# Hybrid SSD and retention block with gated MLP and final norm

A Trainium2 kernel in Tile, and a series of changes to it. Each change is traced through the code, then its result is given.

The kernel handles 1024 tokens in two halves of 512. Every projection is a `Block` whose steps load a weight slab, divide it into a high and a low float32r part, and accumulate three matmul products per step into each of four PSUM banks that `evac` drains. Work of other stages (convolution, rotary embedding, `ssd_pieces`, `ret_pieces`, norms) is hooked between steps with `at` and `spread`, and its matmuls and transposes use the three `"M"` banks, while most blocks use the five `"L"` banks. Intermediate results pass through DRAM tiles such as `zD`, `mixD` and `x2D`, and SBUF tags are reused through rings such as `W`. Tile orders accesses to shared tiles and slots, and `tc.keep_in_program_order` keeps the tensor-engine work in the order of the code.

## The inputs

The reference program's inputs, by name, type and shape:

~~~text
x: float32 [1, 1024, 1024]
norm1_w: float32 [1, 1024]
w_in: float32 [1, 1024, 5648]
conv_w: float32 [1, 4, 1536]
conv_b: float32 [1, 1536]
dt_bias: float32 [1, 16]
a_log: float32 [1, 16]
d_skip: float32 [1, 16]
ssd_norm_w: float32 [1, 1024]
ret_norm_w: float32 [1, 1024]
w_out: float32 [1, 2048, 1024]
norm2_w: float32 [1, 1024]
w_gate: float32 [1, 1024, 2816]
w_up: float32 [1, 1024, 2816]
w_down: float32 [1, 2816, 1024]
final_norm_w: float32 [1024]
~~~

## The kernel

This version passes the check below.

~~~python
from contextlib import ExitStack
import numpy as np
import concourse.bass as bass
import concourse.tile as tile
from concourse import mybir
from concourse._compat import with_exitstack
F32 = mybir.dt.float32
F32R = mybir.dt.float32r
I32 = mybir.dt.int32
AF = mybir.ActivationFunctionType
ALU = mybir.AluOpType
PSUM = bass.MemoryType.PSUM
DRAM = bass.MemoryType.DRAM
P = 128
DM = 1024
SEQ = 1024
TH = 512
NT = TH // P
DFF = 2816
NF = DFF // P
SH, SP_, SG = 16, 64, 2
RH, RD = 8, 64
EPS = 1e-6
C_Z, C_X, C_DT, C_Q, C_K, C_V, C_G = 0, 1024, 2560, 2576, 3088, 3600, 4624
NXB = 12
_o = np.cumsum([0, 128, 128, 128, RH * 128, 8 * 32, 8 * 32, RH, RH, 4])
K_ID, K_TRI, K_SUF, K_RM, K_COS, K_SIN, K_QD, K_KD, K_GC, K_N = [int(v) for v in _o]
def _constants():
    f = np.float32
    c = np.zeros((P, K_N), f)
    i = np.arange(P)
    c[:, K_ID:K_ID + P] = np.eye(P)
    c[:, K_TRI:K_TRI + P] = i[:, None] <= i[None, :]
    c[:, K_SUF:K_SUF + P] = i[:, None] > i[None, :]
    lg = np.log1p(-np.exp2(-5.0 - np.arange(RH)))
    rm = np.exp(-(i[:, None] + 1.0) * lg[None, :]) * RD ** -0.5
    m = (i[:, None] <= i[None, :]).astype(np.float64)
    rm = rm[:, [0, 2, 4, 6, 1, 3, 5, 7]]
    c[:, K_RM:K_RM + RH * P] = (rm[:, :, None] * m[:, None, :]).reshape(P, -1)
    inv = f(10000.0) ** (-np.arange(32, dtype=f) / f(32))
    ang = (np.arange(SEQ, dtype=f)[:, None] * inv[None, :]).astype(np.float64)
    for k0, fn in ((K_COS, np.cos), (K_SIN, np.sin)):
        c[:, k0:k0 + 256] = fn(ang).reshape(8, P, 32).transpose(1, 0, 2).reshape(P, 256)
    c[:, K_QD:K_QD + RH] = np.exp((i[:, None] + 1.0) * lg[None, :])
    c[:, K_KD:K_KD + RH] = np.exp((P - 1.0 - i[:, None]) * lg[None, :]) * RD ** -0.5
    for p in range(4):
        c[:64, K_GC + p] = np.exp(P * lg[2 * p])
        c[64:, K_GC + p] = np.exp(P * lg[2 * p + 1])
    return c
_CONST = _constants()
@with_exitstack
def block_kernel(ctx: ExitStack, tc: tile.TileContext, x, norm1_w, w_in, conv_w, conv_b,
                 dt_bias, a_log, d_skip, ssd_norm_w, ret_norm_w, w_out, norm2_w, w_gate,
                 w_up, w_down, final_norm_w, consts, out):
    nc = tc.nc
    x, w_in, conv_w, w_out = x[0], w_in[0], conv_w[0], w_out[0]
    w_gate, w_up, w_down, out = w_gate[0], w_up[0], w_down[0], out[0]
    sb = ctx.enter_context(tc.tile_pool(name="sb", bufs=1))
    psum = ctx.enter_context(tc.tile_pool(name="psum", bufs=1, space=PSUM))
    dram = ctx.enter_context(tc.tile_pool(name="dram", bufs=1, space=DRAM))
    uid = [0]
    def T(shape, tag, dt=F32, bufs=1):
        uid[0] += 1
        return sb.tile(list(shape), dt, tag=tag, name=f"{tag}_{uid[0]}", bufs=bufs)
    def bank(tag):
        uid[0] += 1
        return psum.tile([P, 512], F32, tag=tag, name=f"{tag}_{uid[0]}", bufs={"L": 5, "M": 3}[tag])
    def dt_(shape, tag, dt=F32):
        return dram.tile(list(shape), dt, tag=tag, name=tag)
    tt, stt, ts = nc.vector.tensor_tensor, nc.vector.scalar_tensor_tensor, nc.vector.tensor_scalar
    act = nc.scalar.activation
    kc = T([P, K_N], "kc")
    rows = T([76, P], "rows")
    nc.sync.dma_start(kc[:, :K_RM], consts[:, :K_RM])
    for r0, n, src in ((0, 8, norm1_w[0].rearrange("(k p) -> k p", p=P)),
                       (8, 8, norm2_w[0].rearrange("(k p) -> k p", p=P)),
                       (16, 48, conv_w.rearrange("j (k p) -> (j k) p", p=P)),
                       (64, 12, conv_b[0].rearrange("(k p) -> k p", p=P))):
        nc.scalar.dma_start(rows[r0:r0 + n, :], src)
    ident = kc[:, K_ID:K_ID + P]
    tri = kc[:, K_TRI:K_TRI + P]
    hb = T([P, 3 * SH], "hb")
    ones = T([P, P], "ones")
    nc.gpsimd.memset(ones, 1.0)
    wbs = T([P, DM], "wb0")
    wbr = T([P, DM], "wb1")
    def load_small():
        nc.sync.dma_start(kc[:, K_RM:], consts[:, K_RM:])
        for j, src in enumerate((dt_bias, a_log, d_skip)):
            nc.scalar.dma_start(hb[:, j * SH:(j + 1) * SH], src[0].partition_broadcast(P))
        act(hb[:, SH:2 * SH], hb[:, SH:2 * SH], AF.Exp)
        ts(hb[:, SH:2 * SH], hb[:, SH:2 * SH], -1.0, None, op0=ALU.mult)
        nc.scalar.dma_start(wbs, ssd_norm_w[0].partition_broadcast(P))
        nc.scalar.dma_start(wbr, ret_norm_w[0].partition_broadcast(P))
        ts(wbr, wbr, 0.5, None, op0=ALU.mult)
    dtb = hb[:, 0:SH]
    aneg = hb[:, SH:2 * SH]
    dsk = hb[:, 2 * SH:3 * SH]
    cols = T([P, 76], "cols")
    def make_cols():
        b = bank("M")
        tc.keep_in_program_order(nc.tensor.transpose(b[:, :76], rows, ident[:76, :76]))
        act(cols[:, 0:16], b[:, 0:16], AF.Copy)
        act(cols[:, 16:76], b[:, 16:76], AF.Copy, scale=0.5)
    halo = T([P, NXB, 3], "halo")
    nc.gpsimd.memset(halo, 0.0)
    S = T([P, SG, 512], "S")
    RS = T([P, 4, P], "RS")
    zD = [[dt_([P, DM], f"zD{h}{c}") for c in range(NT)] for h in range(2)]
    vD = [[dt_([P, DM], f"vD{h}{c}") for c in range(NT)] for h in range(2)]
    gD = [[dt_([P, DM], f"gD{h}{c}") for c in range(NT)] for h in range(2)]
    mixD = [[dt_([8, P, TH], f"mixD{h}{s}") for s in range(2)] for h in range(2)]
    rD = [dt_([NT * SH, P], f"rD{h}") for h in range(2)]
    x2D = [[dt_([P, DM], f"x2D{h}{c}") for c in range(NT)] for h in range(2)]
    def mm(o, a, b, start=True, stop=True):
        tc.keep_in_program_order(nc.tensor.matmul(o, a, b, start=start, stop=stop))
    def tr(o, a):
        tc.keep_in_program_order(nc.tensor.transpose(o, a, ident))
    def copy(i, o, a):
        if i % 2:
            nc.vector.tensor_copy(o, a)
        else:
            act(o, a, AF.Copy)
    def rsqrt(dst, src, scale, eps, n):
        w = T([P, 3, 16], "nw", bufs=3)
        v, t, i = w[:, 0, :n], w[:, 1, :n], w[:, 2, :n]
        ts(v, src, scale, eps, op0=ALU.mult, op1=ALU.add)
        ts(i.bitcast(I32), v.bitcast(I32), 1, None, op0=ALU.logical_shift_right)
        ts(dst.bitcast(I32), i.bitcast(I32), -1.0, 1597463007.0, op0=ALU.mult, op1=ALU.add)
        ts(v, v, -0.5, None, op0=ALU.mult)
        for _ in range(3):
            tt(t, dst, v, op=ALU.mult)
            tt(t, t, dst, op=ALU.mult)
            stt(dst, t, 1.5, dst, op0=ALU.add, op1=ALU.mult)
    def split(pair, src):
        act(pair[:, 0], src, AF.Copy)
        tt(pair[:, 1], src, pair[:, 0].bitcast(F32), op=ALU.subtract)
    def sumsq(dst, src):
        act(T([P, 512], "u", bufs=2), src, AF.Square, accum_out=dst)
    steps = []
    hooks = {}
    def at(i, f):
        hooks.setdefault(i, []).append(f)
    def spread(fs, a, b):
        for j, f in enumerate(fs):
            at(a + (b - a) * j // max(1, len(fs) - 1), f)
    class Block:
        def __init__(self, cm, lhs, srcs, begin, extra=None, pool="L", hold=None):
            self.cm, self.lhs, self.srcs, self.begin, self.extra = cm, lhs, srcs, begin, extra
            self.n = sum(n for _, _, n in srcs)
            self.K = srcs[0][0].shape[0] // P
            self.pool, self.hold = pool, hold
            self.first = len(steps)
            self.raw, self.pair = {}, {}
            steps.extend((self, k) for k in range(self.K))
            self.last = len(steps) - 1
        def load(self, k):
            raw = T([P, 512], "wr", bufs=5)
            o = 0
            for w, c0, n in self.srcs:
                nc.sync.dma_start(raw[:, o:o + n], w[k * P:(k + 1) * P, c0:c0 + n])
                o += n
            self.raw[k] = raw
        def divide(self, k):
            raw, n = self.raw.pop(k), self.n
            if self.hold is not None:
                pair = T([P, 2, 512], self.hold[k], F32R)
            else:
                pair = T([P, 2, 512], "wp", F32R, bufs=3)
            act(pair[:, 0, :n], raw[:, :n], AF.Copy)
            tt(pair[:, 1, :n], raw[:, :n], pair[:, 0, :n].bitcast(F32), op=ALU.subtract)
            self.pair[k] = pair
            if self.extra is not None:
                self.extra(k)
        def three(self, ps, j, k, wp):
            n, a = self.n, self.lhs()[k]
            s = slice(j * P, (j + 1) * P)
            st, sp = k == 0, k == self.K - 1
            if self.cm:
                mm(ps, wp[:, 0, s], a[:, 0, :], st, False)
                mm(ps, wp[:, 0, s], a[:, 1, :], False, False)
                mm(ps, wp[:, 1, s], a[:, 0, :], False, sp)
            else:
                mm(ps[:, :n], a[:, 0, s], wp[:, 0, :n], st, False)
                mm(ps[:, :n], a[:, 0, s], wp[:, 1, :n], False, False)
                mm(ps[:, :n], a[:, 1, s], wp[:, 0, :n], False, sp)
        def run(self, k):
            if k == 0:
                self.evac = self.begin(self)
                self.ps = [bank(self.pool) if self.pool else next(any_bank) for _ in range(4)]
            wp = self.pair.pop(k)
            for j in range(4):
                self.three(self.ps[j], j, k, wp)
                if k == self.K - 1:
                    self.evac(j, self.ps)
    def banks():
        while True:
            for t in "LLLLLMMM":
                yield bank(t)
    any_bank = banks()
    def run_all(lo, hi):
        for i in range(lo, hi):
            while issued[0] < min(i + 5, len(steps)):
                b, k = steps[issued[0]]
                b.load(k)
                issued[0] += 1
            while divided[0] < min(i + 3, len(steps)):
                b, k = steps[divided[0]]
                b.divide(k)
                divided[0] += 1
            b, k = steps[i]
            b.run(k)
            for f in hooks.get(i, []):
                f()
    issued, divided = [0], [0]
    def norm_pieces(get, wcol, tags, res):
        st = {}
        def scale():
            xt, ssq = get()
            rs = T([P, NT], "rs", bufs=2)
            tt(rs, ssq[:, :, 0], ssq[:, :, 1], op=ALU.add)
            rsqrt(rs, rs, 1.0 / DM, EPS, NT)
            for t in range(NT):
                ts(xt[t], xt[t], rs[:, t:t + 1], None, op0=ALU.mult)
            st["x"] = xt
        def one(k):
            def f():
                b = bank("M")
                for t in range(NT):
                    tr(b[:, t * P:(t + 1) * P], st["x"][t][:, k * P:(k + 1) * P])
                hp = T([P, 2, TH], tags[k], F32R)
                w = cols[:, wcol + k:wcol + k + 1]
                act(hp[:, 0, :], b, AF.Copy, scale=w)
                stt(hp[:, 1, :], b, w, hp[:, 0, :].bitcast(F32), op0=ALU.mult, op1=ALU.subtract)
                res.append(hp)
            return f
        return scale, [one(k) for k in range(8)]
    def load_x(h):
        xt = []
        ssq = T([P, NT, 2], "ssq2", bufs=2)
        for t in range(NT):
            a = T([P, DM], f"x{t}")
            nc.sync.dma_start(a, x[h * TH + t * P:h * TH + (t + 1) * P, :])
            for b in range(2):
                sumsq(ssq[:, t, b:b + 1], a[:, b * 512:(b + 1) * 512])
            xt.append(a)
        return xt, ssq
    H = [{"hT": []}, {"hT": []}]
    def xbc_block(h, b):
        d = H[h]
        def conv(c, u, dst):
            def f():
                w = [cols[:, 16 + q * NXB + c:16 + q * NXB + c + 1] for q in range(4)]
                act(dst, u[:, 3:], AF.Identity, scale=w[3], bias=cols[:, 64 + c:65 + c])
                for q in range(3):
                    stt(dst, u[:, q:q + TH], w[q], dst, op0=ALU.mult, op1=ALU.add)
                t = T([P, TH], "u", bufs=2)
                act(t, dst, AF.Tanh)
                stt(dst, t, 1.0, dst, op0=ALU.add, op1=ALU.mult)
            return f
        def begin(blk):
            d.setdefault("xbc", [])
            d["xbc"] += [T([P, 2, TH], f"m{2 * b}"), T([P, 2, TH], f"m{2 * b + 1}")]
            us = {}
            def evac(j, ps):
                c = 4 * b + j
                if j % 2 == 0:
                    us[j // 2] = T([P, 2, TH + 3], f"m{14 + j // 2}")
                u = us[j // 2][:, j % 2, :]
                nc.gpsimd.tensor_copy(u[:, :3], halo[:, c, :])
                copy(j, u[:, 3:], ps[j])
                if h == 0:
                    nc.gpsimd.tensor_copy(halo[:, c, :], u[:, TH:])
                at(blk.last + 1 + 2 * j, conv(c, u, d["xbc"][c // 2][:, c % 2, :]))
            return evac
        return Block(True, lambda: d["hT"], [(w_in, C_X + 512 * b, 512)], begin)
    def spill_block(h, c0, b, dst, hold=None):
        def begin(blk):
            st = {}
            def evac(t, ps):
                if t % 2 == 0:
                    st[t // 2] = T([P, 2, 512], f"x{6 + t // 2}")
                s = st[t // 2][:, t % 2, :]
                copy(t, s, ps[t])
                nc.sync.dma_start(dst[t][:, b * 512:(b + 1) * 512], s)
            return evac
        return Block(False, lambda: H[h]["hT"], [(w_in, c0 + 512 * b, 512)], begin, hold=hold)
    def qk_block(h, b):
        d = H[h]
        c0, n = ((C_DT, 272), (C_Q + 256, 384), (C_K + 128, 384))[b]
        q0, nq, k0, nk = ((0, 4, 0, 0), (4, 4, 0, 2), (0, 0, 2, 6))[b]
        nh = nq + nk
        np_, p0 = nh // 2, (0, 2, 5)[b]
        def v(a):
            return a.rearrange("p (h j d) -> p h j d", j=2, d=32)
        def begin(blk):
            if b == 0:
                d["qk"] = T([P, 8, TH], "qk")
                d["ktok"] = T([P, NT, RH * RD], "ktok")
                d["dtr"] = T([P, NT, SH], "dtr", bufs=2)
            ev, rr = {}, {}
            def rope(t):
                def f():
                    g = h * NT + t
                    ab = T([P, 2, 512], "m14")
                    A, B = ab[:, 0, :nh * RD], ab[:, 1, :nh * RD]
                    if t % 2 == 0:
                        rr["r"] = T([P, 2, 512], "m15")
                    r = rr["r"][:, t % 2, :]
                    rr[t] = r
                    def bc(k):
                        return kc[:, k + 32 * g:k + 32 * g + 32].unsqueeze(1).unsqueeze(1) \
                            .to_broadcast([P, nh, 2, 32])
                    en = v(ev[t // 2][:, t % 2, :nh * RD])
                    tt(v(A), en, bc(K_COS), op=ALU.mult)
                    tt(v(B), en, bc(K_SIN), op=ALU.mult)
                    ro = v(r[:, :nh * RD])
                    tt(ro[:, :, 0, :], v(A)[:, :, 0, :], v(B)[:, :, 1, :], op=ALU.subtract)
                    tt(ro[:, :, 1, :], v(B)[:, :, 0, :], v(A)[:, :, 1, :], op=ALU.add)
                    if nk:
                        nc.gpsimd.tensor_tensor(
                            d["ktok"][:, t, k0 * RD:(k0 + nk) * RD].rearrange(
                                "p (h d) -> p h d", d=RD),
                            r[:, nq * RD:nh * RD].rearrange("p (h d) -> p h d", d=RD),
                            kc[:, K_KD + k0:K_KD + k0 + nk].unsqueeze(2).to_broadcast([P, nk, RD]),
                            op=ALU.mult)
                return f
            def turn(t):
                def f():
                    m = bank("M")
                    for j in range(np_):
                        tr(m[:, j * P:(j + 1) * P], rr[t][:, j * P:(j + 1) * P])
                    act(d["qk"][:, p0:p0 + np_, t * P:(t + 1) * P],
                        m[:, :np_ * P].rearrange("p (j q) -> p j q", q=P), AF.Copy)
                return f
            def evac(t, pss):
                ps = pss[t]
                o = 16 if b == 0 else 0
                if b == 0:
                    tt(d["dtr"][:, t, :], ps[:, :SH], dtb, op=ALU.add)
                if t % 2 == 0:
                    ev[t // 2] = T([P, 2, 512], f"x{6 + t // 2}")
                e = ev[t // 2][:, t % 2, :]
                if nq:
                    tt(e[:, :nq * RD].rearrange("p (h d) -> p h d", d=RD),
                       ps[:, o:o + nq * RD].rearrange("p (h d) -> p h d", d=RD),
                       kc[:, K_QD + q0:K_QD + q0 + nq].unsqueeze(2).to_broadcast([P, nq, RD]),
                       op=ALU.mult)
                if nk:
                    act(e[:, nq * RD:nh * RD], ps[:, o + nq * RD:o + nh * RD], AF.Copy)
                at(blk.last + 1 + 2 * t, rope(t))
                at(blk.last + 3 + 2 * t - t // 3, turn(t))
            return evac
        return Block(False, lambda: d["hT"], [(w_in, c0, n)], begin)
    def dt_stage(h):
        d = H[h]
        n = NT * SH
        w = T([P, 7, n], "dtw")
        xr = d["dtr"].rearrange("p c h -> p (c h)")
        u, s, s2, q, dA = (w[:, j, :] for j in range(5))
        dt, dte = w[:, 5, :], w[:, 6, :]
        act(u, xr, AF.Abs)
        act(u, u, AF.Exp, scale=-1.0)
        ts(s, u, 2.0, None, op0=ALU.add)
        nc.vector.reciprocal(s, s)
        tt(s, s, u, op=ALU.mult)
        tt(s2, s, s, op=ALU.mult)
        ts(q, s2, 1.0 / 17, None, op0=ALU.mult)
        for m in (15, 13, 11, 9, 7, 5, 3):
            stt(q, q, 1.0 / m, s2, op0=ALU.add, op1=ALU.mult)
        stt(q, q, 1.0, s, op0=ALU.add, op1=ALU.mult)
        ts(u, xr, 0.0, None, op0=ALU.max)
        stt(dt, q, 2.0, u, op0=ALU.mult, op1=ALU.add)
        tt(dA.rearrange("p (c h) -> p c h", h=SH), dt.rearrange("p (c h) -> p c h", h=SH),
           aneg.unsqueeze(1).to_broadcast([P, NT, SH]), op=ALU.mult)
        d["dt"], d["dte"], d["dA"] = dt, dte, dA
    def cs_stage(h):
        d = H[h]
        n = NT * SH
        dA = d["dA"]
        b = bank("M")
        mm(b[:, 0:n], tri, dA)
        mm(b[:, n:2 * n], kc[:, K_SUF:K_SUF + P], dA)
        mm(b[:, 2 * n:3 * n], ones, dA)
        mm(b[:n, 3 * n:3 * n + P], dA, tri)
        a = T([n, P], "at")
        nc.vector.tensor_copy(a, b[:n, 3 * n:3 * n + P])
        nc.sync.dma_start(rD[h], a)
        ex = T([P, 4, n], "ex", bufs=2)
        nc.vector.tensor_copy(ex[:, 0, :], b[:, :n])
        act(ex[:, 1:4, :], b[:, :3 * n].rearrange("p (j n) -> p j n", n=n), AF.Exp)
        tt(d["dte"], d["dt"], ex[:, 2, :], op=ALU.mult)
        d["ex"] = ex
    def hbc(a, c, g, n=SP_):
        o = c * SH + g * 8
        return a[:, o:o + 8].unsqueeze(2).to_broadcast([P, 8, n])
    def v8(a, n=SP_):
        return a.rearrange("p (h d) -> p h d", d=n)
    def ring(tags):
        i = [0]
        def W(shape):
            i[0] += 1
            return T(shape, tags[(i[0] - 1) % len(tags)])
        return W
    def ssd_pieces(h, W):
        d = H[h]
        st = {}
        def s1(c, g):
            def f():
                ex, xbc = d["ex"], d["xbc"]
                cs = slice(c * P, (c + 1) * P)
                r0 = c * SH + g * 8
                E = W([P, 8, P])
                nc.sync.dma_start(E, rD[h][r0:r0 + 8, :].partition_broadcast(P))
                if g == 0:
                    z = T([P, DM], f"x{4 + c % 2}")
                    nc.sync.dma_start(z, zD[h][c])
                    tz = W([P, DM])
                    act(tz, z, AF.Tanh, scale=0.5)
                    stt(z, tz, 1.0, z, op0=ALU.add, op1=ALU.mult)
                    st[c] = z, T([P, 2], "ss", bufs=2)
                bT, cT = xbc[4][:, g, cs], xbc[5][:, g, cs]
                bc = bank("M")
                tr(bc[:, :P], bT)
                mm(bc[:, P:2 * P], bT, cT)
                b2 = W([P, 1024])
                btok, cbm, xdte = b2[:, 0:P], b2[:, P:2 * P], b2[:, 512:1024]
                act(btok, bc[:, :P], AF.Copy)
                tt(cbm, bc[:, P:2 * P], tri, op=ALU.mult)
                xp = bank("M")
                for j in range(4):
                    ch = 4 * g + j
                    tr(xp[:, j * P:(j + 1) * P], xbc[ch // 2][:, ch % 2, cs])
                xw = W([P, 2, 512])
                xd, xdt = xw[:, 0, :], xw[:, 1, :]
                tt(v8(xdt), v8(xp), hbc(d["dt"], c, g), op=ALU.mult)
                tt(v8(xdte), v8(xp), hbc(d["dte"], c, g), op=ALU.mult)
                tt(v8(xd), v8(xp), dsk[:, g * 8:g * 8 + 8].unsqueeze(2)
                   .to_broadcast([P, 8, SP_]), op=ALU.mult)
                for q in range(8):
                    ts(E[:, q, :], E[:, q, :], ex[:, 0, r0 + q:r0 + q + 1], 0.0,
                       op0=ALU.subtract, op1=ALU.min)
                act(E, E, AF.Exp)
                tt(E, E, cbm.unsqueeze(1).to_broadcast([P, 8, P]), op=ALU.mult)
                st[c, g] = E, btok, xdte, xd, xdt, cT
            return f
        def s2(c, g):
            def f():
                ex = d["ex"]
                z, ss = st[c]
                E, btok, xdte, xd, xdt, cT = st.pop((c, g))
                first = h == 0 and c == 0
                yp = bank("M")
                for q in range(8):
                    mm(yp[:, q * SP_:(q + 1) * SP_], E[:, q, :], xdt[:, q * SP_:(q + 1) * SP_])
                y = W([P, 512])
                if first:
                    tt(y, yp, xd, op=ALU.add)
                else:
                    yo = bank("M")
                    mm(yo, cT, S[:, g, :])
                    tt(v8(y), v8(yo), hbc(ex[:, 1, :], c, g), op=ALU.mult)
                    tt(y, yp, y, op=ALU.add)
                    tt(y, y, xd, op=ALU.add)
                zg = z[:, g * 512:(g + 1) * 512]
                tt(zg, y, zg, op=ALU.mult)
                act(y, zg, AF.Square, accum_out=ss[:, g:g + 1])
                if not (h == 1 and c == NT - 1):
                    sp = bank("M")
                    mm(sp, btok, xdte)
                    if first:
                        nc.vector.tensor_copy(S[:, g, :], sp)
                    else:
                        tt(v8(S[:, g, :]), v8(S[:, g, :]), hbc(ex[:, 3, :], c, g), op=ALU.mult)
                        tt(S[:, g, :], S[:, g, :], sp, op=ALU.add)
                if g == 1:
                    rs = T([P, 2], "rs2", bufs=2)
                    rsqrt(rs, ss, 1.0 / 512, 4 * EPS, 2)
                    for q in range(SG):
                        zq = z[:, q * 512:(q + 1) * 512]
                        stt(zq, zq, rs[:, q:q + 1], wbs[:, q * 512:(q + 1) * 512],
                            op0=ALU.mult, op1=ALU.mult)
            return f
        def s3(c):
            def f():
                z, _ = st.pop(c)
                o = W([P, 8, P])
                for g in range(SG):
                    m = bank("M")
                    for j in range(4):
                        i = 4 * g + j
                        tr(m[:, j * P:(j + 1) * P], z[:, i * P:(i + 1) * P])
                    act(o[:, 4 * g:4 * g + 4, :], m.rearrange("p (j q) -> p j q", q=P), AF.Copy)
                nc.sync.dma_start(mixD[h][0][:, :, c * P:(c + 1) * P].rearrange("j p q -> p j q"),
                                  o)
            return f
        o = [s1(0, 0), s1(0, 1)]
        for c in range(NT):
            o.append(s2(c, 0))
            o += [s3(c - 1)] * (c > 0)
            if c + 1 < NT:
                o.append(s1(c + 1, 0))
            o.append(s2(c, 1))
            if c + 1 < NT:
                o.append(s1(c + 1, 1))
        return o + [s3(NT - 1)]
    def ret_pieces(h, W):
        d = H[h]
        st = {}
        def r1(c):
            def f():
                qk = d["qk"]
                cs = slice(c * P, (c + 1) * P)
                v = T([P, DM], f"x{2 * (c % 2)}")
                nc.sync.dma_start(v, vD[h][c])
                gr = T([P, DM], f"x{2 * (c % 2) + 1}")
                nc.sync.dma_start(gr, gD[h][c])
                gate = W([P, DM])
                act(gate, gr, AF.Tanh, scale=0.5)
                stt(gate, gate, 1.0, gr, op0=ALU.add, op1=ALU.mult)
                tt(gate, gate, wbr, op=ALU.mult)
                sc = W([P, RH, P])
                for b in range(2):
                    m = bank("M")
                    r = slice(64 * b, 64 * b + 64)
                    for j in range(4):
                        mm(m[:, j * P:(j + 1) * P], qk[r, 4 + j, cs], qk[r, j, cs])
                    tt(sc[:, 4 * b:4 * b + 4, :].rearrange("p j q -> p (j q)"), m,
                       kc[:, K_RM + 512 * b:K_RM + 512 * (b + 1)], op=ALU.mult)
                st[c] = v, gate, sc
            return f
        def r2(c):
            def f():
                qk, ktok = d["qk"], d["ktok"]
                cs = slice(c * P, (c + 1) * P)
                first = h == 0 and c == 0
                v, gate, sc = st.pop(c)
                yn = W([P, RH, P])
                bs = T([P, RH, 6], "bs", bufs=2)
                for b in range(2):
                    m = bank("M")
                    r = slice(64 * b, 64 * b + 64)
                    for j in range(4):
                        q = 2 * j + b
                        o = m[:, j * P:(j + 1) * P]
                        mm(o, sc[:, 4 * b + j, :], v[:, q * P:(q + 1) * P], True, first)
                        if not first:
                            mm(o, qk[r, j, cs], RS[r, j, :], False, True)
                    yb = yn.rearrange("p (j b) q -> p j b q", b=2)[:, :, b, :]
                    act(yb, m.rearrange("p (j q) -> p j q", q=P), AF.Copy)
                if not (h == 1 and c == NT - 1):
                    sp = bank("M")
                    for q in range(RH):
                        r = slice(64 * (q % 2), 64 * (q % 2) + 64)
                        mm(sp[r, (q // 2) * P:(q // 2 + 1) * P],
                           ktok[:, c, q * RD:(q + 1) * RD], v[:, q * P:(q + 1) * P])
                    if first:
                        nc.vector.tensor_copy(RS.rearrange("p j q -> p (j q)"), sp)
                    else:
                        for p in range(4):
                            stt(RS[:, p, :], RS[:, p, :], kc[:, K_GC + p:K_GC + p + 1],
                                sp[:, p * P:(p + 1) * P], op0=ALU.mult, op1=ALU.add)
                for q in range(RH):
                    nc.vector.bn_stats(out=bs[:, q, :], in_=yn[:, q, :])
                mv = T([P, 4, RH], "mv", bufs=2)
                mu, va, dd, rs = (mv[:, j, :] for j in range(4))
                tt(mu, bs[:, :, 1], bs[:, :, 4], op=ALU.add)
                ts(mu, mu, 0.5, None, op0=ALU.mult)
                tt(dd, bs[:, :, 1], bs[:, :, 4], op=ALU.subtract)
                tt(dd, dd, dd, op=ALU.mult)
                tt(va, bs[:, :, 2], bs[:, :, 5], op=ALU.add)
                ts(va, va, 1.0 / P, None, op0=ALU.mult)
                stt(va, dd, 0.25, va, op0=ALU.mult, op1=ALU.add)
                rsqrt(rs, va, 1.0, EPS, RH)
                for q in range(RH):
                    ts(yn[:, q, :], yn[:, q, :], mu[:, q:q + 1], rs[:, q:q + 1],
                       op0=ALU.subtract, op1=ALU.mult)
                yf = yn.rearrange("p j q -> p (j q)")
                tt(yf, yf, gate, op=ALU.mult)
                st[c] = yn
            return f
        def r3(c):
            def f():
                yn = st.pop(c)
                o = W([P, 8, P])
                for b in range(2):
                    m = bank("M")
                    for j in range(4):
                        tr(m[:, j * P:(j + 1) * P], yn[:, 4 * b + j, :])
                    act(o[:, 4 * b:4 * b + 4, :], m.rearrange("p (j q) -> p j q", q=P), AF.Copy)
                nc.sync.dma_start(mixD[h][1][:, :, c * P:(c + 1) * P].rearrange("j p q -> p j q"),
                                  o)
            return f
        o = [r1(0)]
        for c in range(NT):
            o.append(r2(c))
            o += [r1(c + 1)] * (c + 1 < NT)
            o.append(r3(c))
        return o
    def out_blocks(h):
        d = H[h]
        def extra(k):
            raw = T([P, 512], "wr", bufs=5)
            nc.sync.dma_start(raw, mixD[h][k // 8][k % 8])
            pair = T([P, 2, TH], f"m{k}", F32R)
            split(pair, raw)
            d.setdefault("mix", []).append(pair)
        def begin(b):
            def f(blk):
                cs = slice(b * 512, (b + 1) * 512)
                if b == 0:
                    d["x2"] = [T([P, DM], f"x{4 * (1 - h) + t}") for t in range(NT)]
                    d["ssq"] = T([P, NT, 2], "ssq2", bufs=2)
                    for t in range(NT):
                        nc.sync.dma_start(d["x2"][t], x[h * TH + t * P:h * TH + (t + 1) * P, :])
                def evac(t, ps):
                    xr = d["x2"][t]
                    tt(xr[:, cs], ps[t], xr[:, cs], op=ALU.add)
                    nc.sync.dma_start(x2D[h][t][:, cs], xr[:, cs])
                    sumsq(d["ssq"][:, t, b:b + 1], xr[:, cs])
                return evac
            return f
        for b in range(2):
            yield Block(False, lambda: d["mix"], [(w_out, b * 512, 512)], begin(b),
                        extra if b == 0 else None)
    def gate_up_block(h, b):
        d = H[h]
        def begin(blk):
            if b == 0:
                d["aT"] = [T([P, 2, TH], f"m{k}", F32R) for k in range(16)]
                q1 = T([P, 4, 2, TH], "qk", F32R)
                q2 = T([P, 2, 2, TH], "ktok", F32R)
                d["aT"] += [q1[:, k] for k in range(4)] + [q2[:, k] for k in range(2)]
            def evac(j, ps):
                if j < 2:
                    return
                f = 2 * b + j - 2
                g, u = ps[j - 2], ps[j]
                if j == 2:
                    t = T([P, 2, TH], "S")
                    t, a = t[:, 0, :], t[:, 1, :]
                else:
                    t, a = T([P, TH], "u", bufs=2), T([P, TH], "u", bufs=2)
                act(t, g, AF.Tanh, scale=0.5)
                stt(t, t, 1.0, g, op0=ALU.add, op1=ALU.mult)
                stt(a, u, 0.5, t, op0=ALU.mult, op1=ALU.mult)
                split(d["aT"][f], a)
            return evac
        return Block(True, lambda: d["hT2"], [(w_gate, 256 * b, 256), (w_up, 256 * b, 256)], begin,
                     pool=None)
    def down_block(h, b):
        d = H[h]
        def begin(blk):
            cs = slice(b * 512, (b + 1) * 512)
            if b == 0:
                d["x3"] = [T([P, DM], f"x{4 * (1 - h) + t}") for t in range(NT)]
                d["ssq3"] = T([P, NT, 2], "fq", bufs=2)
                for t in range(NT):
                    nc.sync.dma_start(d["x3"][t], x2D[h][t])
            def evac(t, ps):
                xr, ssq = d["x3"][t], d["ssq3"]
                tt(xr[:, cs], ps[t], xr[:, cs], op=ALU.add)
                sumsq(ssq[:, t, b:b + 1], xr[:, cs])
                if b == 1:
                    s = T([P, 2], "fs", bufs=4)
                    tt(s[:, 0:1], ssq[:, t, 0:1], ssq[:, t, 1:2], op=ALU.add)
                    rsqrt(s[:, 1:2], s[:, 0:1], 1.0 / DM, EPS, 1)
                    stt(xr, xr, s[:, 1:2], wbf[0], op0=ALU.mult, op1=ALU.mult)
                    nc.sync.dma_start(out[h * TH + t * P:h * TH + (t + 1) * P, :], xr)
            return evac
        return Block(False, lambda: d["aT"], [(w_down, b * 512, 512)], begin)
    HT = [f"h{k}" for k in range(8)]
    WS = [f"m{k}" for k in range(6, 14)]
    wbf = []
    for h in range(2):
        d = H[h]
        A = [spill_block(h, C_Z, 0, zD[h])]
        A += [xbc_block(h, b) for b in range(3)]
        A.append(qk_block(h, 0))
        A.append(spill_block(h, C_Z, 1, zD[h]))
        d["A"] = A
        B = [qk_block(h, b) for b in (1, 2)]
        B += [spill_block(h, C_V, b, vD[h]) for b in range(2)]
        B += [spill_block(h, C_G, b, gD[h]) for b in range(2)]
        d["B"] = B
    for h in range(2):
        H[h]["O"] = list(out_blocks(h))
    for h in range(2):
        d = H[h]
        d["GU"] = [gate_up_block(h, b) for b in range(NF // 2)]
        d["D"] = [down_block(h, b) for b in range(2)]
    xin = load_x(0)
    make_cols()
    load_small()
    scale, ks = norm_pieces(lambda: xin, 0, HT, H[0]["hT"])
    scale()
    for f in ks:
        f()
    for h in range(2):
        d = H[h]
        b0 = d["B"][0].first
        at(d["A"][5].first + 1, lambda h=h: dt_stage(h))
        at(d["A"][5].first + 5, lambda h=h: cs_stage(h))
        spread(ssd_pieces(h, ring(WS)), d["A"][5].first + 7, d["B"][5].last - 4)
        if h == 0:
            got = {}
            def ld():
                got["x"] = load_x(1)
            at(d["B"][4].first, ld)
            scale, ks = norm_pieces(lambda: got["x"], 0, HT, H[1]["hT"])
            at(d["B"][5].first - 1, scale)
            for k in range(8):
                at(d["B"][5].first + k + (k < 7), ks[k])
            spread(ret_pieces(0, ring(WS)), H[1]["A"][0].first + 2, H[1]["A"][5].first + 5)
        else:
            spread(ret_pieces(1, ring(HT)), H[0]["O"][0].first + 2, H[0]["O"][1].last - 2)
    for h in range(2):
        d = H[h]
        d["hT2"] = []
        scale, ks = norm_pieces(lambda d=d: (d["x2"], d["ssq"]), 8, HT, d["hT2"])
        s0 = (H[1]["O"][0] if h == 0 else H[0]["D"][0]).first
        at(s0 + 2, scale)
        for k in range(8):
            at(s0 + 5 + 2 * k, ks[k])
    def load_final():
        wbf.append(T([P, DM], "wb0"))
        nc.scalar.dma_start(wbf[0], final_norm_w.partition_broadcast(P))
    at(H[0]["GU"][2].first, load_final)
    run_all(0, len(steps))
_INS = ['x', 'norm1_w', 'w_in', 'conv_w', 'conv_b', 'dt_bias', 'a_log', 'd_skip', 'ssd_norm_w',
        'ret_norm_w', 'w_out', 'norm2_w', 'w_gate', 'w_up', 'w_down', 'final_norm_w']
_OUTS = [((1, 1024, 1024), 'float32')]
def kernel(**inputs):
    import concourse.bacc as _bacc
    from concourse.bass_utils import run_bass_kernel_spmd as _run
    nc = _bacc.Bacc("TRN2", target_bir_lowering=False, num_devices=1)
    arrays, args = {}, []
    for name in _INS + ["consts"]:
        a = np.ascontiguousarray(_CONST if name == "consts" else inputs[name])
        arrays[f"in_{name}_dram"] = a
        args.append(nc.dram_tensor(f"in_{name}_dram", a.shape, mybir.dt.from_np(a.dtype),
                                   kind="ExternalInput").ap())
    for i, (shape, dtype) in enumerate(_OUTS):
        dt = mybir.dt.from_np(np.dtype(dtype))
        args.append(nc.dram_tensor(f"out_{i}_dram", shape, dt, kind="ExternalOutput").ap())
    with tile.TileContext(nc) as tc:
        block_kernel(tc, *args)
    r = _run(nc, [arrays], core_ids=[0])
    got = tuple(r.results[0][f"out_{i}_dram"] for i in range(len(_OUTS)))
    return got[0]
~~~

## The check

Each version is built for the chip and then run in the instruction-level simulator with its race detector on. The run must end, and the outputs must be finite and agree with the reference within bounds. A version can fail by a data race (a PSUM bank conflict among them), a semaphore race, a deadlock, NaN or inf, wrong values, a read of memory that it has not written, or a refusal by the build. The simulator fills memory that was never written with NaN and refuses most reads of bytes that still belong to an earlier tile. Tile gives a tile its slot at its first write; tiles of one tag take their slots in the order in which the code first writes them, while other ready work may be reordered; a deadlock over slots is found when the kernel is built.

## Change 1, to the kernel above

~~~diff
--- before.py
+++ after.py
@@ -497,7 +497,6 @@
         o = [s1(0, 0), s1(0, 1)]
         for c in range(NT):
             o.append(s2(c, 0))
-            o += [s3(c - 1)] * (c > 0)
             if c + 1 < NT:
                 o.append(s1(c + 1, 0))
             o.append(s2(c, 1))
@@ -668,7 +667,8 @@
                     stt(xr, xr, s[:, 1:2], wbf[0], op0=ALU.mult, op1=ALU.mult)
                     nc.sync.dma_start(out[h * TH + t * P:h * TH + (t + 1) * P, :], xr)
             return evac
-        return Block(False, lambda: d["aT"], [(w_down, b * 512, 512)], begin)
+        return Block(False, lambda: d["aT"], [(w_down, b * 512, 512)], begin,
+                     pool=None)
     HT = [f"h{k}" for k in range(8)]
     WS = [f"m{k}" for k in range(6, 14)]
     wbf = []
~~~

The change drops the `s3(c - 1)` entries from the list `ssd_pieces` returns, leaving `s3(NT - 1)`, and gives `down_block` `pool=None`, so its banks come from `any_bank`. Two things are to be checked: whether every part of `mixD[h][0]` that `extra` loads has been written, and whether `norm_pieces` can get its `bank("M")` tiles while a `down_block` holds its four banks.

`s3(c)` writes the columns `c * P:(c + 1) * P` of `mixD[h][0]`. With NT = 4 and only `s3(NT - 1)` listed, columns 384 to 511 are written, while `extra(k)` loads all 512 of a slab. Columns 0 to 383 are read unwritten. That is a fault of the run; slots are settled earlier, in the build, so the second place is met first.

`banks()` cycles through `"LLLLLMMM"`. The 11 `gate_up_block`s of half 0 draw 44 banks, and 44 mod 8 is 4, so `down_block(0, 0)` draws L, M, M, M at k = 0. It keeps all three M slots until `evac` at k = 21. `at(s0 + 5 + 2 * k, ks[k])` runs half 1's `ks[0]` after step k = 5, and its `b = bank("M")` finds no slot.

`tr` and `mm` both pass through `tc.keep_in_program_order`, so the transposes into `b` precede the matmuls of k = 6 to 21. The transposes wait for a slot, the slot for `evac`, `evac` for the last matmuls, and those for the transposes.

Verdict: it deadlocks.

Result: the version deadlocked.

~~~text
DeadlockException: Deadlock detected!
Tile x0_1963_12245 (needed by I-12250, InstDMACopy from kernel.py::658) is waiting for a slot of tag 'x0' of pool 'sb' (bufs=1); all of that tag's slots are held by x0_1156_6978.
Tile x1_1964_12246 (needed by I-12251, InstDMACopy from kernel.py::658) is waiting for a slot of tag 'x1' of pool 'sb' (bufs=1); all of that tag's slots are held by x1_1157_6979.
Tile x2_1965_12247 (needed by I-12252, InstDMACopy from kernel.py::658) is waiting for a slot of tag 'x2' of pool 'sb' (bufs=1); all of that tag's slots are held by x2_1158_6980.
Tile x3_1966_12248 (needed by I-12253, InstDMACopy from kernel.py::658) is waiting for a slot of tag 'x3' of pool 'sb' (bufs=1); all of that tag's slots are held by x3_1159_6981.
[cut]
~~~

## Change 2, to the kernel above

~~~diff
--- before.py
+++ after.py
@@ -453,7 +453,7 @@
                 yp = bank("M")
                 for q in range(8):
                     mm(yp[:, q * SP_:(q + 1) * SP_], E[:, q, :], xdt[:, q * SP_:(q + 1) * SP_])
-                y = W([P, 512])
+                y = T([P, 512], "u", bufs=2)
                 if first:
                     tt(y, yp, xd, op=ALU.add)
                 else:
~~~

The change takes the tile `y` in `s2` from the tag `"u"` with two buffers instead of from the ring `W`. Two things are to be checked: whether each `W` tile of `s1` is last read before the shortened ring hands its slot to a later tile, and whether `y` shares the two `"u"` slots with `conv` and `sumsq` without a circular wait.

Each chunk now takes eight `W` tiles on eight tags: four in `s1(c, 0)`, three in `s1(c, 1)`, and `o` in `s3`. Tiles 9 to 11 of `s1(1, 0)` follow `E`, `tz` and `b2` of `s1(0, 0)`, finished by `s2(0, 0)`. Tiles 12 to 15 follow tiles read last in `s2(0, 0)` or `s2(0, 1)`. From chunk 2 on, each `s1` tile follows its namesake of the previous chunk, and `s2(c - 1, g)` is listed before `s1(c, g)`. The last `o` follows `E` of `s1(3, 0)`. Every slot is finished with by earlier code.

`y` is first written once `yp`, and `yo` where used, exist; it ends with `act(y, zg, AF.Square, accum_out=ss[:, g:g + 1])`. The operations between read `xd`, `z` and PSUM and take no further `"u"` tile. `conv` holds `t` for two instructions, and `sumsq` only writes its tile. The `conv` hooks of a half end at `A[3].last + 7`, before its pieces start at `A[5].first + 7`. Every holder finishes on operands of earlier code, so no wait closes on itself.

Verdict: it passes the check.

Result: the version passed the check.

## Change 3, to the kernel above

~~~diff
--- before.py
+++ after.py
@@ -497,7 +497,6 @@
         o = [s1(0, 0), s1(0, 1)]
         for c in range(NT):
             o.append(s2(c, 0))
-            o += [s3(c - 1)] * (c > 0)
             if c + 1 < NT:
                 o.append(s1(c + 1, 0))
             o.append(s2(c, 1))
~~~

The change drops the `s3(c - 1)` entries that `ssd_pieces` places after `s2(c, 0)`, leaving `s3(NT - 1)` at the end of the list. Two things are to be checked: whether the ring `W` and the `z` slots `x4` and `x5` are still released before their next first write, and whether every column of `mixD[h][0]` is written before `extra` loads it.

Without the inner `s3`, each chunk before the last takes nine `W` tiles on eight tags, so tile n follows tile n − 8. `y` of `s2(1, 1)` is tile 22 and follows `E` of `s1(1, 1)`, tile 14; the `yp` matmuls that read that `E` come before the first write of `y`. `xw` of `s1(2, 0)`, tile 21, follows `y` of `s2(0, 1)`. The rest also follow readers listed earlier. The `z` of chunk 2 takes `x4` after the last `stt` on chunk 0's `z`, in `s2(0, 1)`, which is listed before `s1(2, 0)`. Ring and `z` slots are released in time.

`s3(c)` holds the DMA into `mixD[h][0][:, :, c * P:(c + 1) * P]`. NT is 4, and `s3(3)` alone remains, so columns 384 to 511 of the eight slabs are written. In `out_blocks(0)`, `extra(0)` issues `nc.sync.dma_start(raw, mixD[h][k // 8][k % 8])`, a slab of 128 by 512. Columns 0 to 383, the tokens of chunks 0 to 2, were never written. The load reads the simulator's NaN fill, which `split` would pass on to the `w_out` matmuls.

Verdict: it produces NaN or inf.

Result: the version produced NaN or inf.

~~~text
NonfiniteError: mixD00_104 has 49152 nan elements, 75%
~~~

## Change 4, on top of change 2

~~~diff
--- before.py
+++ after.py
@@ -71,12 +71,12 @@
     act = nc.scalar.activation
     kc = T([P, K_N], "kc")
     rows = T([76, P], "rows")
-    nc.sync.dma_start(kc[:, :K_RM], consts[:, :K_RM])
+    nc.scalar.dma_start(kc[:, :K_RM], consts[:, :K_RM])
     for r0, n, src in ((0, 8, norm1_w[0].rearrange("(k p) -> k p", p=P)),
                        (8, 8, norm2_w[0].rearrange("(k p) -> k p", p=P)),
                        (16, 48, conv_w.rearrange("j (k p) -> (j k) p", p=P)),
                        (64, 12, conv_b[0].rearrange("(k p) -> k p", p=P))):
-        nc.scalar.dma_start(rows[r0:r0 + n, :], src)
+        (nc.scalar if n == 8 else nc.gpsimd).dma_start(rows[r0:r0 + n, :], src)
     ident = kc[:, K_ID:K_ID + P]
     tri = kc[:, K_TRI:K_TRI + P]
     hb = T([P, 3 * SH], "hb")
@@ -84,15 +84,16 @@
     nc.gpsimd.memset(ones, 1.0)
     wbs = T([P, DM], "wb0")
     wbr = T([P, DM], "wb1")
+    def use_small():
+        act(hb[:, SH:2 * SH], hb[:, SH:2 * SH], AF.Exp)
+        ts(hb[:, SH:2 * SH], hb[:, SH:2 * SH], -1.0, None, op0=ALU.mult)
+        ts(wbr, wbr, 0.5, None, op0=ALU.mult)
     def load_small():
         nc.sync.dma_start(kc[:, K_RM:], consts[:, K_RM:])
         for j, src in enumerate((dt_bias, a_log, d_skip)):
-            nc.scalar.dma_start(hb[:, j * SH:(j + 1) * SH], src[0].partition_broadcast(P))
-        act(hb[:, SH:2 * SH], hb[:, SH:2 * SH], AF.Exp)
-        ts(hb[:, SH:2 * SH], hb[:, SH:2 * SH], -1.0, None, op0=ALU.mult)
-        nc.scalar.dma_start(wbs, ssd_norm_w[0].partition_broadcast(P))
-        nc.scalar.dma_start(wbr, ret_norm_w[0].partition_broadcast(P))
-        ts(wbr, wbr, 0.5, None, op0=ALU.mult)
+            nc.gpsimd.dma_start(hb[:, j * SH:(j + 1) * SH], src[0].partition_broadcast(P))
+        nc.gpsimd.dma_start(wbs, ssd_norm_w[0].partition_broadcast(P))
+        nc.gpsimd.dma_start(wbr, ret_norm_w[0].partition_broadcast(P))
     dtb = hb[:, 0:SH]
     aneg = hb[:, SH:2 * SH]
     dsk = hb[:, 2 * SH:3 * SH]
@@ -112,6 +113,9 @@
     mixD = [[dt_([8, P, TH], f"mixD{h}{s}") for s in range(2)] for h in range(2)]
     rD = [dt_([NT * SH, P], f"rD{h}") for h in range(2)]
     x2D = [[dt_([P, DM], f"x2D{h}{c}") for c in range(NT)] for h in range(2)]
+    PRIO = 400
+    HT = [f"h{k}" for k in range(8)]
+    WS = [f"m{k}" for k in range(6, 14)]
     def mm(o, a, b, start=True, stop=True):
         tc.keep_in_program_order(nc.tensor.matmul(o, a, b, start=start, stop=stop))
     def tr(o, a):
@@ -138,6 +142,7 @@
     def sumsq(dst, src):
         act(T([P, 512], "u", bufs=2), src, AF.Square, accum_out=dst)
     steps = []
+    newest = {}
     hooks = {}
     def at(i, f):
         hooks.setdefault(i, []).append(f)
@@ -163,12 +168,13 @@
             self.raw[k] = raw
         def divide(self, k):
             raw, n = self.raw.pop(k), self.n
-            if self.hold is not None:
-                pair = T([P, 2, 512], self.hold[k], F32R)
+            if self.hold and k >= self.K - 8:
+                pair = T([P, 2, 512], self.hold[k - self.K + 8], F32R)
             else:
                 pair = T([P, 2, 512], "wp", F32R, bufs=3)
-            act(pair[:, 0, :n], raw[:, :n], AF.Copy)
-            tt(pair[:, 1, :n], raw[:, :n], pair[:, 0, :n].bitcast(F32), op=ALU.subtract)
+            newest["act"] = act(pair[:, 0, :n], raw[:, :n], AF.Copy).ins
+            newest["dve"] = tt(pair[:, 1, :n], raw[:, :n], pair[:, 0, :n].bitcast(F32),
+                               op=ALU.subtract).ins
             self.pair[k] = pair
             if self.extra is not None:
                 self.extra(k)
@@ -188,25 +194,45 @@
             if k == 0:
                 self.evac = self.begin(self)
                 self.ps = [bank(self.pool) if self.pool else next(any_bank) for _ in range(4)]
+            k0 = self.K - 8
+            if self.hold and k >= k0:
+                j, q = divmod(k - k0, 2)
+                for kk in range(k0 + 4 * q, k0 + 4 * q + 4):
+                    self.three(self.ps[j], j, kk, self.pair[kk])
+                if q:
+                    with tc.high_priority(PRIO):
+                        self.evac(j, self.ps)
+                return
             wp = self.pair.pop(k)
             for j in range(4):
                 self.three(self.ps[j], j, k, wp)
                 if k == self.K - 1:
-                    self.evac(j, self.ps)
+                    with tc.high_priority(PRIO):
+                        self.evac(j, self.ps)
     def banks():
         while True:
             for t in "LLLLLMMM":
                 yield bank(t)
     any_bank = banks()
+    def ahead(i):
+        n = i + 3
+        for b, k in steps[i:i + 9]:
+            if b.hold:
+                g = b.last - 7
+                if g - 3 <= i <= b.last:
+                    n = max(n, min(b.last + 1, g + 2 * (i - g + 3)))
+        return min(n, len(steps))
     def run_all(lo, hi):
         for i in range(lo, hi):
-            while issued[0] < min(i + 5, len(steps)):
-                b, k = steps[issued[0]]
-                b.load(k)
-                issued[0] += 1
-            while divided[0] < min(i + 3, len(steps)):
+            n = ahead(i)
+            while divided[0] < n:
+                while issued[0] < min(divided[0] + 3, len(steps)):
+                    b, k = steps[issued[0]]
+                    b.load(k)
+                    issued[0] += 1
                 b, k = steps[divided[0]]
-                b.divide(k)
+                with tc.high_priority(PRIO):
+                    b.divide(k)
                 divided[0] += 1
             b, k = steps[i]
             b.run(k)
@@ -668,13 +694,12 @@
                     stt(xr, xr, s[:, 1:2], wbf[0], op0=ALU.mult, op1=ALU.mult)
                     nc.sync.dma_start(out[h * TH + t * P:h * TH + (t + 1) * P, :], xr)
             return evac
-        return Block(False, lambda: d["aT"], [(w_down, b * 512, 512)], begin)
-    HT = [f"h{k}" for k in range(8)]
-    WS = [f"m{k}" for k in range(6, 14)]
+        return Block(False, lambda: d["aT"], [(w_down, b * 512, 512)], begin,
+                     hold=HT if h == 1 and b == 1 else None)
     wbf = []
     for h in range(2):
         d = H[h]
-        A = [spill_block(h, C_Z, 0, zD[h])]
+        A = [spill_block(h, C_Z, 0, zD[h], [f"m{k}" for k in range(8)] if h == 0 else None)]
         A += [xbc_block(h, b) for b in range(3)]
         A.append(qk_block(h, 0))
         A.append(spill_block(h, C_Z, 1, zD[h]))
~~~

The change moves small loads to other queues, splits their arithmetic into `use_small`, raises some priorities, and holds eight divided pairs for two blocks so `run` works bank by bank. Two things are to be checked: whether `hb` and `wbr` hold their transformed values when `dt_stage` and `r1` read them, and whether `ahead` has every held pair divided, in a free slot, before `three` reads it.

`load_small` now only issues DMAs, among them raw `a_log` into `hb[:, SH:2 * SH]` and `ret_norm_w` into `wbr`. The Exp, the factor −1.0 and the factor 0.5 stand in `use_small`, a name that occurs only at its `def`; the set-up calls `make_cols()` and `load_small()`. So `aneg` is raw `a_log`, and `wbr` is not halved.

For the first `spill_block`, g = 0: `ahead(0)` is 6 and `ahead(1)` is 8, while `run(0)` reads pairs 0 to 3 and `run(1)` pairs 4 to 7, in unused tags `m0` to `m7`. The last `down_block` gets g + 6 and g + 8 likewise, on `HT` tags idle since the gate blocks. This place holds.

`dt_stage` forms `dA` from a softplus, which is positive, times `aneg`. The sign that kept every sum at or below zero is gone. Heads with positive `a_log` add up over 128 tokens, and the `AF.Exp` into `ex[:, 1:4, :]` in `cs_stage` overflows above about 88.7. The doubled gate comes later, since `r1(0)` is hooked in `H[1]["A"]`.

Verdict: it produces NaN or inf.

Result: the version produced NaN or inf.

~~~text
NonfiniteError: dt.float32@M_204_1256_set:[[512, 128], [1, 192]]_acted has 9005 nonfinite elements, 36.64143880208333%
~~~

## Change 5, to the kernel above

~~~diff
--- before.py
+++ after.py
@@ -497,13 +497,12 @@
         o = [s1(0, 0), s1(0, 1)]
         for c in range(NT):
             o.append(s2(c, 0))
-            o += [s3(c - 1)] * (c > 0)
             if c + 1 < NT:
                 o.append(s1(c + 1, 0))
             o.append(s2(c, 1))
             if c + 1 < NT:
-                o.append(s1(c + 1, 1))
-        return o + [s3(NT - 1)]
+                o += [s3(c - 1)] * (c > 0) + [s1(c + 1, 1)]
+        return o + [s3(NT - 2), s3(NT - 1)]
     def ret_pieces(h, W):
         d = H[h]
         st = {}
@@ -668,7 +667,8 @@
                     stt(xr, xr, s[:, 1:2], wbf[0], op0=ALU.mult, op1=ALU.mult)
                     nc.sync.dma_start(out[h * TH + t * P:h * TH + (t + 1) * P, :], xr)
             return evac
-        return Block(False, lambda: d["aT"], [(w_down, b * 512, 512)], begin)
+        return Block(False, lambda: d["aT"], [(w_down, b * 512, 512)], begin,
+                     pool=None)
     HT = [f"h{k}" for k in range(8)]
     WS = [f"m{k}" for k in range(6, 14)]
     wbf = []
~~~

The change moves `s3(c - 1)` to between `s2(c, 1)` and `s1(c + 1, 1)`, appends `s3(NT - 2)` near the end, and gives `down_block` `pool=None`. Two things are to be checked: whether each `W` slot's last reader precedes the tile that next takes it in the new order, and whether `norm_pieces` can get `bank("M")` while `down_block` holds banks from `any_bank`.

A chunk takes ten `W` tiles on eight tags. In list order, `xw` of `s1(2, 1)` is tile 26 and follows tile 18, `E` of `s1(2, 0)`, which is read later, in `s2(2, 0)`; `xw` of `s1(3, 1)` follows `E` of `s1(3, 0)` alike. Those `yp` matmuls need nothing from the waiting tile, and `xp` keeps one M bank of three, so both waits end. The other tiles come after their predecessors' last readers. The ring holds.

`any_bank` cycles through `"LLLLLMMM"`. Half 0's 11 `gate_up_block`s draw 44 banks, so `down_block(0, 0)` starts at position 4 and draws L, M, M, M, held from k = 0 to `evac` at k = 21. `ks[0]` of half 1, hooked at `s0 + 5`, asks for `bank("M")` inside those 22 steps: three slots, all held.

Its `tr` calls are kept in program order ahead of the `mm` calls of k = 6 to 21. `evac` needs the last `mm`, the slot needs `evac`, and the transposes need the slot, so nothing moves.

Verdict: it deadlocks.

Result: the version deadlocked.

~~~text
DeadlockException: Deadlock detected!
Tile x0_1981_12329 (needed by I-12334, InstDMACopy from kernel.py::658) is waiting for a slot of tag 'x0' of pool 'sb' (bufs=1); all of that tag's slots are held by x0_1174_7062.
Tile x1_1982_12330 (needed by I-12335, InstDMACopy from kernel.py::658) is waiting for a slot of tag 'x1' of pool 'sb' (bufs=1); all of that tag's slots are held by x1_1175_7063.
Tile x2_1983_12331 (needed by I-12336, InstDMACopy from kernel.py::658) is waiting for a slot of tag 'x2' of pool 'sb' (bufs=1); all of that tag's slots are held by x2_1176_7064.
Tile x3_1984_12332 (needed by I-12337, InstDMACopy from kernel.py::658) is waiting for a slot of tag 'x3' of pool 'sb' (bufs=1); all of that tag's slots are held by x3_1177_7065.
[cut]
~~~
